# A change to a kernel

A Trainium2 kernel in Tile for eight cores. Each change is traced through the code before it is run; then its result is given, and at the end why.

## The inputs

From the reference program:

~~~python
D_MODEL = 1024
BATCH = 1
SEQ = 1024
DEPTH = 1
CHUNK = 128
SG_HEADS = 8
SG_WIDTH = D_MODEL
SG_HEAD_DIM = SG_WIDTH // SG_HEADS
CV_WIDTH = D_MODEL
CV_K = 31
FFN_DIM = 2816
FFN_K = 3
EPS = 1e-6
IN_COLS = 2 * SG_WIDTH + 2 * CV_WIDTH + 2 * D_MODEL
kernel_name = "hybrid_gmlp_conformer_convffn_encoder"
_drawn_inputs = setup_float32
def setup_float32(seed: int = 0) -> dict:
    key = jax.random.key(0)
    ks = jax.random.split(key, 20)
    f32 = jnp.float32
    L, D = DEPTH, D_MODEL
    def nrm(k, shape, scale):
        return jax.random.normal(k, shape, f32) * scale
    return {
        "x": jax.random.normal(ks[0], (BATCH, SEQ, D), f32),
        "norm1_g": 1.0 + nrm(ks[1], (L, D), 0.02),
        "w_in": nrm(ks[2], (L, D, IN_COLS), D ** -0.5),
        "sg_ln_g": 1.0 + nrm(ks[3], (L, SG_WIDTH), 0.02),
        "sg_ln_b": nrm(ks[4], (L, SG_WIDTH), 0.02),
        "sg_w": nrm(ks[5], (L, SG_HEADS, CHUNK, CHUNK), CHUNK ** -0.5),
        "sg_b": 1.0 + nrm(ks[6], (L, SG_HEADS, CHUNK), 0.1),
        "w_a_out": nrm(ks[7], (L, SG_WIDTH, D), SG_WIDTH ** -0.5),
        "cv_dw_w": nrm(ks[8], (L, CV_K, CV_WIDTH), CV_K ** -0.5),
        "cv_dw_b": nrm(ks[9], (L, CV_WIDTH), 0.02),
        "cv_ln_g": 1.0 + nrm(ks[10], (L, CV_WIDTH), 0.02),
        "cv_ln_b": nrm(ks[11], (L, CV_WIDTH), 0.02),
        "w_b_out": nrm(ks[12], (L, CV_WIDTH, D), CV_WIDTH ** -0.5),
        "w_o": nrm(ks[13], (L, D, D), D ** -0.5),
        "norm2_g": 1.0 + nrm(ks[14], (L, D), 0.02),
        "w_up": nrm(ks[15], (L, D, 2 * FFN_DIM), D ** -0.5),
        "ffn_dw_w": nrm(ks[16], (L, FFN_K, FFN_DIM), FFN_K ** -0.5),
        "ffn_dw_b": nrm(ks[17], (L, FFN_DIM), 0.02),
        "w_down": nrm(ks[18], (L, FFN_DIM, D), FFN_DIM ** -0.5),
        "final_g": 1.0 + nrm(ks[19], (D,), 0.02),
    }
def setup_float32(seed=0):
    import zlib
    import numpy as np
    out = dict(_drawn_inputs(seed))
    spreads = {}
    factors = {'norm1_g': 3.482,
     'sg_ln_g': 8.0,
     'sg_ln_b': 8.0,
     'cv_dw_b': 18.937,
     'cv_ln_g': 62.352,
     'cv_ln_b': 64.0,
     'norm2_g': 12.288,
     'ffn_dw_b': 16.894,
     'final_g': 8.047,
     'sg_b': 3.819}
    for name, (base, spread) in spreads.items():
        noise = np.random.default_rng([zlib.crc32(name.encode()), seed]).standard_normal(out[name].shape)
        drawn = base * np.exp(spread * noise) if base else spread * noise
        out[name] = __import__('jax').numpy.asarray(drawn.astype(out[name].dtype))
    for name, factor in factors.items():
        out[name] = (out[name] * factor).astype(out[name].dtype)
    return out
def setup_inputs():
    return {k: jnp.asarray(v).astype(jnp.bfloat16) for k, v in setup_float32(0).items()}
~~~

## The kernel

This version passes the check below. Lines that stand in the diff are not repeated here, as marked.

~~~python
from contextlib import ExitStack
import concourse.bass as bass
import concourse.tile as tile
from concourse import mybir
from concourse.masks import make_identity
from concourse.replica_groups import get_cc_xor_peer_info
BF = mybir.dt.bfloat16
F32 = mybir.dt.float32
ACT = mybir.ActivationFunctionType
OP = mybir.AluOpType
ALL = ("core_a", "core_b", "hbm")
GROUPS = [list(range(8))]
P = 128
EPS = 1e-6
MB = [128, 128, 96]
def input_shard_spec():
    return {
        "cv_dw_w": (None, None, ALL),
        "cv_dw_b": (None, ALL),
# ... lines 20 to 25 stand in the diff
    out = outs[0]
    V, A, G, PE, SP = nc.vector, nc.scalar, nc.gpsimd, nc.tensor, nc.sync
    pid = SP.partition_id()
    with ExitStack() as ctx:
        sb = ctx.enter_context(tc.sbuf_pool(name="sb", bufs=1))
        ov = ctx.enter_context(tc.sbuf_pool(name="ov", bufs=1))
        rot = ctx.enter_context(tc.sbuf_pool(name="rot", bufs=2))
        ps = ctx.enter_context(tc.psum_pool(name="ps", bufs=6))
        pst = ctx.enter_context(tc.psum_pool(name="pst", bufs=2))
        ET = mybir.EngineType
        ctx.enter_context(tc.manual_schedule(engines={ET.PE, ET.Activation, ET.DVE, ET.SP, ET.Pool}))
        def after(dma, ins):
            tc.add_manual_dep(
                dma.ins,
                ins.ins.name,
                mybir.DependencyInfo(mybir.DependencyClass.Sync, mybir.DependencyReason.DATA),
                reason="pace",
            )
        def T(shape, dt, name):
            return sb.tile(list(shape), dt, name=name)
        def O(shape, dt, name, kb):
            return ov.tile(list(shape), dt, name=name, offset=int(kb * 1024))
        def MM(shape=(P, 512)):
            return ps.tile(list(shape), F32, tag="mm", name="mm")
        def TP():
            return pst.tile([P, 4, P], BF, tag="tp", name="tp")
        nrecv = T([P, 8, 1024], BF, "nrecv")
        uvrecv = T([P, 8, 256], BF, "uvrecv")
        grecv = T([P, 8, 256], BF, "grecv")
# ... lines 55 to 64 stand in the diff
        g1 = T([P, 8], BF, "g1")
        SP.dma_start(out=g1[:], in_=ins["norm1_g"][0].rearrange("(k p) -> p k", p=P))
        win_ag = O([P, 8, 2, P], BF, "win_ag", 0)
        win_uv = O([P, 8, 256], BF, "win_uv", 4)
        win_gg = O([P, 8, 256], BF, "win_gg", 8)
        def wslice(c0, n, k0, k1):
            return w_in[0, k0 * P : k1 * P, bass.ds(pid * n + c0, n)].rearrange("(k p) c -> p k c", p=P)
        for k0 in (0, 4):
            for gi, c0 in ((1, 3072), (0, 2048)):
                SP.dma_start(out=win_ag[:, k0 : k0 + 4, gi, :], in_=wslice(c0, 128, k0, k0 + 4))
        taps = T([32, P], BF, "taps")
        G.memset(taps[:], 0.0)
        SP.dma_start(out=taps[0:31, :], in_=ins["cv_dw_w"][0])
        cvb = T([P, 1], BF, "cvb")
        SP.dma_start(out=cvb[:], in_=ins["cv_dw_b"].rearrange("o c -> c o"))
        warm = T([P, 512], BF, "warm")
        V.memset(warm[:], 0.0)
        wact = T([P, 1], F32, "wact")
        V.memset(wact[:], 0.0)
        A.activation(wact[:], wact[:], ACT.Gelu_apprx_tanh)
        ident = T([P, P], BF, "ident")
        make_identity(nc, ident[:])
        mhalf = T([P, 1], F32, "mhalf")
        G.memset(mhalf[:], -0.5)
        ones = T([P, P], BF, "ones")
        G.memset(ones[:], 1.0)
        identf = T([P, P], F32, "identf")
        V.tensor_copy(identf[:], ident[:])
        onesf = T([P, P], F32, "onesf")
        G.memset(onesf[:], 1.0)
        hT = O([P, 1056], BF, "hT", 26.5)
        G.memset(hT[:, 0:15], 0.0)
        G.memset(hT[:, 1039:1056], 0.0)
        def warmup(n):
            pm = MM()
# ... lines 100 to 106 stand in the diff
                s = sems.pop()
                n = cc.remote_dma_broadcast_einops(dst, src, remote_sem=s, **kw)
                cc.wait_inc(s, n, acquire=[dst])
            def a2a(dst, src):
                send(dst, src, rearrange="R p S f -> S p R f")
            def ag(dst, src):
                send(dst, src, repeat="R p f -> S p R f")
            def rstd(ssq, n):
                t = rot.tile([P, 1], F32, name="rs_t")
                if n == 2:
                    G.tensor_scalar(t[:], ssq[:, 0:1], ssq[:, 1:2], EPS, OP.add, OP.add)
                else:
                    G.tensor_scalar(t[:], ssq[:, 0:1], EPS, None, OP.add)
                r = rot.tile([P, 1], F32, name="rs_r")
                G.tensor_tensor(r[:], t[:], mhalf[:], OP.pow)
                return r
            def sumsq(src, dst):
                junk = rot.tile([P, 512], BF, name="junk")
                A.activation(junk[:], src, ACT.Square, scale=1.0 / 32, accum_out=dst)
            nsend = T([P, 8, P], BF, "nsend")
            nfl = nsend[:].rearrange("p a b -> p (a b)")
            def transposes(src, h):
                tp = TP()
                for k in range(4):
                    PE.transpose(tp[:, k, :], src[:, (h * 4 + k) * P : (h * 4 + k + 1) * P], ident[:])
                return tp
            def send_T(src, g, k0, k1):
                tp = TP()
                for k in range(k0, k1):
                    PE.transpose(tp[:, k - k0, :], src[:, k * P : (k + 1) * P], ident[:])
                e = V.tensor_tensor(
                    nsend[:, k0:k1, :],
                    tp[:, 0 : k1 - k0, :],
                    g[:, k0:k1].unsqueeze(2).to_broadcast([P, k1 - k0, P]),
                    OP.mult,
                )
                sl = slice(k0 * P, k1 * P)
                ag(nrecv[:, :, sl], nfl[:, sl])
                return e
            def send_row(r, dst):
                pr = pst.tile([1, P], F32, tag="tp", name="pr")
                PE.matmul(pr[:], r[:], identf[:], start=True, stop=True)
                rs = rot.tile([1, 2, P], BF, name="rs_row")
                V.tensor_copy(rs[:, 0, :], pr[:])
                e = V.tensor_tensor(rs[:, 1, :], pr[:], rs[:, 0, :], OP.subtract)
                ag(dst[:].rearrange("o r a t -> o r (a t)"), rs[:].rearrange("o a t -> o (a t)"))
                return e
            Rb = T([P, 1024], F32, "Rb")
            def bcast_row(row):
                for t in range(2):
                    pr = pst.tile([P, 512], F32, tag="tp", name="prb")
                    for a in range(2):
                        m = PE.matmul(
                            pr[:].rearrange("p (r t) -> p r t", r=4),
                            ones[0:1, :],
                            row[:, t * 4 : (t + 1) * 4, a, :],
                            start=(a == 0),
                            stop=(a == 1),
                        )
                    A.copy(Rb[:, t * 512 : (t + 1) * 512], pr[:])
                return m
            nr = nrecv[:].rearrange("p r (k t) -> p r k t", k=8)
            warmup(10)
            ss1 = T([P, 2], F32, "ss1")
            sumsq(xo[:, 0:512], ss1[:, 0:1])
            junkv = rot.tile([P, 512], BF, name="junk")
            V.scalar_tensor_tensor(
                junkv[:], xo[:, 512:1024], 1.0 / 1024, xo[:, 512:1024], OP.mult, OP.mult, accum_out=ss1[:, 1:2]
            )
            r1 = rstd(ss1, 2)
            nn = T([P, 1024], BF, "nn")
            V.tensor_scalar(nn[:, 0:512], xo[:, 0:512], r1[:], None, OP.mult)
            A.activation(nn[:, 512:1024], xo[:, 512:1024], ACT.Copy, scale=r1[:])
            for p in PIECES:
                send_T(nn, g1, *p)
            wsc = MM((P, 4, 8))
            for b in range(4):
                for j in range(4):
                    PE.matmul(
                        wsc[32 * j : 32 * j + 32, b, :],
                        taps[:, 32 * b : 32 * b + 32],
                        ident[0:32, 8 * j : 8 * j + 8],
                        start=True,
                        stop=True,
                        tile_position=(0, 32 * j),
                    )
            e4 = T([P, 32], BF, "e4")
            for j in range(4):
                G.tensor_copy(e4[32 * j : 32 * j + 32, :], ident[32 * j : 32 * j + 32, 32 * j : 32 * j + 32])
            cw = T([P, 32, 32], BF, "cw")
            V.scalar_tensor_tensor(
                cw[:],
                e4[:].unsqueeze(1).to_broadcast([P, 32, 32]),
                0.5,
                wsc[:].rearrange("p b i -> p (b i)").unsqueeze(2).to_broadcast([P, 32, 32]),
                OP.mult,
                OP.mult,
            )
            warmup(1)
            agmm = []
            acc = {(gi, t): MM() for t in range(2) for gi in (1, 0)}
            for k in range(8):
                for (gi, t), pm in acc.items():
                    m = PE.matmul(
                        pm[:].rearrange("p (r t) -> p r t", r=4),
                        win_ag[:, k, gi, :],
                        nr[:, t * 4 : (t + 1) * 4, k, :],
                        start=(k == 0),
                        stop=(k == 7),
                    )
                    agmm.append(m)
            for k0 in (0, 4):
                d = SP.dma_start(out=win_uv[:, k0 : k0 + 4, :], in_=wslice(0, 256, k0, k0 + 4))
                if k0 == 0:
                    after(d, agmm[4])
            for k0 in (0, 4):
                d = SP.dma_start(out=win_gg[:, k0 : k0 + 4, :], in_=wslice(4096, 256, k0, k0 + 4))
            sgw = O([P, 8, P], BF, "sgw", 20.5)
            SP.dma_start(out=sgw[:], in_=ins["sg_w"][0].rearrange("h i j -> i h j"))
            sgb = T([P, 8], BF, "sgb")
            SP.dma_start(out=sgb[:], in_=ins["sg_b"][0].rearrange("h i -> i h"))
            gB, bB = O([P, 1024], BF, "gB", 22.5), O([P, 1024], BF, "bB", 24.5)
            SP.dma_start(out=gB[:], in_=ins["sg_ln_g"].broadcast_to([P, 1024]))
            SP.dma_start(out=bB[:], in_=ins["sg_ln_b"].broadcast_to([P, 1024]))
            cg, cb, g2 = (T([P, 8], BF, n) for n in ("cg", "cb", "g2"))
            for t, n in ((cg, "cv_ln_g"), (cb, "cv_ln_b"), (g2, "norm2_g")):
                SP.dma_start(out=t[:], in_=ins[n][0].rearrange("(k p) -> p k", p=P))
            wa, wb, wo = (T([P, 8, 1024], BF, n) for n in ("wa", "wb", "wo"))
            def load_rows(w, name):
                v = ins[name][0].rearrange("(r p) c -> p r c", p=P)
                first = None
                for r in range(8):
                    for i in range(2):
                        sl = slice(i * 512, (i + 1) * 512)
                        d = SP.dma_start(out=w[:, r, sl], in_=v[:, r, sl])
                        first = first or d
# ... lines 243 to 249 stand in the diff
                )
            for j in range(4):
                for b in range(4):
                    (SP if b % 2 else G).dma_start(
                        out=X[32 * j : 32 * j + 32, b, 0:1031],
                        in_=hT[32 * b : 32 * b + 32, 8 * j : 8 * j + 1031],
                    )
            load_rows(wa, "w_a_out")
            load_rows(wb, "w_b_out")
            load_rows(wo, "w_o")
            wup = T([P, 8, 704], BF, "wup")
            for k0 in range(0, 8, 2):
                for i in range(2):
                    SP.dma_start(
                        out=wup[:, k0 : k0 + 2, i * 352 : (i + 1) * 352],
                        in_=ins["w_up"][0, k0 * P : (k0 + 2) * P, bass.ds(pid * 352 + i * 2816, 352)].rearrange(
                            "(k p) c -> p k c", p=P
                        ),
                    )
            fw, fb = T([P, 3, 3], BF, "fw"), T([P, 3], BF, "fb")
            G.memset(fw[:, 2, :], 0.0)
            G.memset(fb[:, 2:3], 0.0)
            for b in range(3):
# ... lines 273 to 297 stand in the diff
            sgbf = T([P, 8], F32, "sgbf")
            V.tensor_copy(sgbf[:], sgb[:])
            cgh, cbh = T([P, 8], F32, "cgh"), T([P, 8], F32, "cbh")
            V.tensor_scalar(cgh[:], cg[:], 0.5, None, OP.mult)
            V.tensor_scalar(cbh[:], cb[:], 0.5, None, OP.mult)
            def natural(w, c):
                pm = MM((P, 256))
                for k in range(8):
                    PE.matmul(pm[:], nr[:, c, k, :], w[:, k, :], start=(k == 0), stop=(k == 7))
                return pm
            uvsend = O([P, 8, 256], BF, "uvsend", 30.75)
# ... lines 309 to 314 stand in the diff
                for i in range(8):
                    for b in range(4):
                        PE.matmul(
                            pc[32 * b : 32 * b + 32, :],
                            cw[:, b * 8 + i, :],
                            X[:, b, i + t * 512 : i + t * 512 + 512],
                            start=(i == 0),
                            stop=(i == 7),
                            tile_position=(0, 32 * b),
                        )
                sl = slice(t * 4, t * 4 + 4)
                pv = pc[:].rearrange("p (s t) -> p s t", s=4)
# ... lines 327 to 333 stand in the diff
            pstat = MM((P, 8, 2))
            for s in range(8):
                PE.matmul(pstat[:, s, 0:1], csend[:, s, :], ones[:, 0:1], start=True, stop=True)
                PE.matmul(pstat[:, s, 1:2], csq[:, s, :], ones[:, 0:1], start=True, stop=True)
            ssend = T([P, 8, 2], F32, "ssend")
            V.tensor_copy(ssend[:], pstat[:])
            a2a(srecv[:], ssend[:])
            gate(1)
            gate(2)
            gate(3)
            st, mv = T([P, 2, 6], F32, "st"), T([P, 2], F32, "mv")
            vr = uvrecv[:].rearrange("p a b -> p (a b)")
            for i in range(2):
# ... lines 347 to 359 stand in the diff
                for j in range(4):
                    h = i * 4 + j
                    PE.matmul(
                        pm[:, j * P : (j + 1) * P], wsT[:, h, :], vn[:, h * P : (h + 1) * P], start=True, stop=True
                    )
                pmx.append(pm)
            tot, sm = T([P, 2], F32, "tot"), T([P, 4], F32, "sm")
            V.tensor_reduce(tot[:], srecv[:].rearrange("p r f -> p f r"), mybir.AxisListType.X, OP.add)
            V.tensor_scalar(sm[:, 0:2], tot[:], 1.0 / 1024, None, OP.mult)
            V.tensor_tensor(sm[:, 2:3], sm[:, 0:1], sm[:, 0:1], OP.mult)
            V.tensor_tensor(sm[:, 3:4], sm[:, 1:2], sm[:, 2:3], OP.subtract)
            V.tensor_scalar(sm[:, 3:4], sm[:, 3:4], 0.0, None, OP.max)
            rc = rstd(sm[:, 3:4], 1)
            for h in range(8):
                if h == 3:
                    dgs = T([P, 2, P], F32, "dgs")
                    V.tensor_scalar(dgs[:, 0, :], identf[:], rc[:], None, OP.mult)
                    V.tensor_scalar(dgs[:, 1, :], dgs[:, 0, :], sm[:, 0:1], None, OP.mult)
                sl = slice(h * P, (h + 1) * P)
                V.scalar_tensor_tensor(
                    sgu[:, sl], pmx[h // 4][:, (h % 4) * P : (h % 4 + 1) * P], sgbf[:, h : h + 1], vr[:, sl], OP.add, OP.mult
                )
            gate(6)
            gate(7)
            a2a(grecv[:], gsend[:])
            def evac(tp, dst, h, eng=V):
                if eng is A:
# ... lines 387 to 400 stand in the diff
                    grecv[:, first + i * 2 : first + (i + 1) * 2, :],
                    1.0,
                    pm[:].rearrange("p (r c) -> p r c", r=2),
                    OP.add,
                    OP.mult,
                )
            pya = [MM(), MM()]
            for i, h in ((0, 0), (1, 0), (0, 1), (1, 1)):
                for r in range(h * 4, h * 4 + 4):
                    PE.matmul(
                        pya[i][:], sguT[:, r, :], wa[:, r, i * 512 : (i + 1) * 512], start=(r == 0), stop=(r == 7)
                    )
            cn, ct, cy = (O([P, 8, P], BF, n, kb) for n, kb in (("cn", 26.5), ("ct", 28.75), ("cy", 30.75)))
            sT = csq
            m1 = O([P, 1024], F32, "m1", 20.5)
            mg = vn
            mT = sguT
            for q in range(2):
                sl = slice(q * 4, q * 4 + 4)
                V.tensor_tensor(cn[:, sl, :], crecv[:, sl, :], rb[:, 0:1, :].to_broadcast([P, 4, P]), OP.mult)
                V.tensor_tensor(cn[:, sl, :], cn[:, sl, :], rb[:, 1:2, :].to_broadcast([P, 4, P]), OP.subtract)
                for r in range(q * 4, q * 4 + 4):
                    A.activation(ct[:, r, :], cn[:, r, :], ACT.Tanh, bias=cbh[:, r : r + 1], scale=cgh[:, r : r + 1])
                    G.tensor_scalar(cy[:, r, :], cn[:, r, :], cgh[:, r : r + 1], cbh[:, r : r + 1], OP.mult, OP.add)
            for q in range(2):
                for r in range(q * 4, q * 4 + 4, 2):
                    V.scalar_tensor_tensor(
                        sT[:, r : r + 2, :], ct[:, r : r + 2, :], 1.0, cy[:, r : r + 2, :], OP.add, OP.mult
                    )
                gated(pya[q], q, 0, m1[:, q * 512 : (q + 1) * 512])
            w2 = wup[:].rearrange("p k (two c) -> p k two c", two=2)
            w2a = O([P, 8, 2, 64], BF, "w2a", 32.75)
            for gv in range(2):
                G.tensor_copy(w2a[:, :, gv, :], w2[:, :, gv, 256:320])
            pyb = [MM(), MM()]
            pho = [MM(), MM()]
            def wb_mm(i, r0, r1):
                for r in range(r0, r1):
                    PE.matmul(
                        pyb[i][:], sT[:, r, :], wb[:, r, i * 512 : (i + 1) * 512], start=(r == 0), stop=(r == 7)
                    )
            def wo_mm(i, r0, r1):
                for r in range(r0, r1):
                    PE.matmul(
                        pho[i][:], mT[:, r, :], wo[:, r, i * 512 : (i + 1) * 512], start=(r == 0), stop=(r == 7)
                    )
            def merge(i):
                sl = slice(i * 512, (i + 1) * 512)
                m2 = rot.tile([P, 512], F32, name="f4", bufs=4)
                gated(pyb[i], i, 4, m2[:])
                V.tensor_tensor(mg[:, sl], m2[:], m1[:, sl], OP.add)
            wb_mm(0, 0, 8)
            merge(0)
            wb_mm(1, 0, 6)
            evac(transposes(mg, 0), mT, 0, A)
            wb_mm(1, 6, 8)
            merge(1)
            wo_mm(0, 0, 4)
            wo_mm(1, 0, 3)
# ... lines 460 to 466 stand in the diff
            def hq(q):
                sl = slice(q * 256, (q + 1) * 256)
                V.scalar_tensor_tensor(
# ... lines 470 to 477 stand in the diff
            send_T(hb, g2f, 0, 1)
            send_T(hb, g2f, 1, 2)
            wo_mm(1, 7, 8)
            hq(2)
            hq(3)
            send_T(hb, g2f, 2, 4)
            hfull(1)
            hfull(0)
            send_T(hb, g2f, 4, 6)
            send_T(hb, g2f, 6, 8)
# ... lines 488 to 493 stand in the diff
            def up(accs, c0, ks, hook=None):
                for k in ks:
                    for (b, t), pm in accs.items():
                        m = MB[b]
                        PE.matmul(
                            pm[:m].rearrange("p (r t) -> p r t", r=4),
                            wup[:, k, c0 + b * P : c0 + b * P + m],
                            nr[:, t * 4 : (t + 1) * 4, k, :],
                            start=(k == 0),
                            stop=(k == 7),
                        )
            gT = [O([P, 1026], BF, f"gT{b}", 34.75 + 2.25 * b) for b in range(3)]
            for b in range(3):
                G.memset(gT[b][:, 0:1], 0.0)
                G.memset(gT[b][:, 1025:1026], 0.0)
            def gate_out(accs):
                for (b, t), pm in accs.items():
                    m = MB[b]
                    sl = slice(t * 512, (t + 1) * 512)
                    V.tensor_tensor(gT[b][:m, 1 + t * 512 : 1 + (t + 1) * 512], pm[:m], Rb[:m, sl], OP.mult)
# ... lines 514 to 528 stand in the diff
                A.activation(
                    ac[:m],
                    gT[b][:m, 1 + t * 512 : 513 + t * 512],
                    ACT.Identity,
                    bias=fbf[:m, b : b + 1],
                    scale=fwf[:m, b, 1:2],
                )
            def tap02(b, t):
                m = MB[b]
                o = t * 512
# ... lines 539 to 563 stand in the diff
                    PE.matmul(
                        pA[t][:].rearrange("p (r t) -> p r t", r=4),
                        w2a[:, k, :, :].rearrange("p a b -> p (a b)"),
                        nr[:, t * 4 : (t + 1) * 4, k, :],
                        start=(k == 0),
                        stop=(k == 7),
                    )
            pB = MM()
            for k in range(8):
                for j in range(4):
                    gv, t = divmod(j, 2)
                    PE.matmul(
                        pB[32 * j : 32 * j + 32].rearrange("p (r t) -> p r t", r=4),
                        w2[:, k, gv, 320:352],
                        nr[:, t * 4 : (t + 1) * 4, k, :],
                        start=(k == 0),
# ... lines 580 to 595 stand in the diff
                    gT[2][64:96, 1 + t * 512 : 1 + (t + 1) * 512],
                    pB[32 * t : 32 * t + 32],
# ... lines 598 to 685 stand in the diff
~~~

## The check

Each version is built for the chip and then run in the instruction-level simulator with its race detector on. The run must end, and the outputs must be finite and agree with the reference within bounds. A version can fail by a data race, a semaphore race, a deadlock, NaN or inf, wrong values, a read of memory that it has not written, or a refusal by the build. The simulator fills memory that was never written with NaN and refuses most reads of bytes that still belong to an earlier tile. Tile gives a tile its slot at its first write; tiles of one tag take their slots in the order in which the code first writes them, while other ready work may be reordered; a deadlock over slots is found when the kernel is built.

## Change 1, to the kernel above

~~~diff
--- before.py
+++ after.py
@@ -20,6 +20,8 @@
         "ffn_dw_w": (None, None, ALL),
         "ffn_dw_b": (None, ALL),
         "x": (None, ALL, None),
+        "w_down": (None, None, "core_a"),
+        "final_g": ("core_a",),
     }
 def kernel(tc: tile.TileContext, ins: dict, outs: list) -> None:
     nc = tc.nc
@@ -55,10 +57,11 @@
         crecv = T([P, 8, P], BF, "crecv")
         srecv = T([P, 8, 2], F32, "srecv")
         rrow = T([1, 8, 2, P], BF, "rrow")
-        arecv = [T([P, 8, P], BF, f"arecv{b}") for b in range(3)]
-        r3recv = T([P, 8], F32, "r3recv")
-        G.memset(r3recv[:], 0.0)
-        recvs = [nrecv, r3recv, uvrecv, grecv, crecv, srecv, rrow, *arecv]
+        arecv = {(b, t): T([P, 8, P], BF, f"arecv{b}{t}") for b in range(3) for t in range(2)}
+        res = T([P, 2, 513], F32, "res")
+        fin = T([P, 8, 516], BF, "fin")
+        V.memset(fin[:], 0.0)
+        recvs = [nrecv, uvrecv, grecv, crecv, srecv, rrow, res, fin, *arecv.values()]
         w_in = ins["w_in"]
         xo = T([P, 1024], BF, "xo")
         SP.dma_start(out=xo[:], in_=ins["x"][0])
@@ -100,7 +103,7 @@
             for _ in range(n):
                 PE.matmul(pm[:], warm[:, 0:P], warm[:], start=True, stop=True)
         PIECES = [(0, 1), (1, 2), (2, 4), (4, 6), (6, 8)]
-        nsems = 2 * len(PIECES) + 1 + 4 + 3 + 12
+        nsems = 2 * len(PIECES) + 1 + 4 + 6 + 1 + 4
         with tc.collective(replica_groups=GROUPS, shared_outs=[t[:] for t in recvs], sems=nsems) as cc:
             sems = list(cc.sems)
             def send(dst, src, **kw):
@@ -243,7 +246,7 @@
                 return first
             X = O([P, 4, 1032], BF, "X", 12)
             for t in range(2):
-                tg = rot.tile([P, 512], BF, name="tg", bufs=4)
+                tg = rot.tile([P, 512], BF, name="tg")
                 A.activation(tg[:], acc[1, t][:], ACT.Tanh, scale=0.5)
                 V.scalar_tensor_tensor(
                     hT[:, 15 + t * 512 : 15 + (t + 1) * 512], tg[:], 1.0, acc[0, t][:], OP.add, OP.mult
@@ -273,25 +276,16 @@
                 m = MB[b]
                 SP.dma_start(out=fw[:m, b, :], in_=ins["ffn_dw_w"][0, :, b * P : b * P + m].rearrange("k c -> c k"))
                 SP.dma_start(out=fb[:m, b : b + 1], in_=ins["ffn_dw_b"][:, b * P : b * P + m].rearrange("o c -> c o"))
-            fg = T([P, 1024], BF, "fg")
-            SP.dma_start(out=fg[:], in_=ins["final_g"][:].unsqueeze(0).broadcast_to([P, 1024]))
-            wd = [T([P, 8, 1024], BF, "wd0"), wa, None]
+            fg = T([P, 512], BF, "fg")
+            SP.dma_start(out=fg[:], in_=ins["final_g"][:].unsqueeze(0).broadcast_to([P, 512]))
+            wd = [T([P, 8, 512], BF, "wd0"), T([P, 8, 512], BF, "wd1"), None]
             wdv = ins["w_down"][0].rearrange("(r f) c -> f r c", r=8)
             def load_wd(b, r0=0, r1=8):
                 ds = []
                 for r in range(r0, r1):
-                    for i in range(2):
-                        sl = slice(i * 512, (i + 1) * 512)
-                        d = SP.dma_start(out=wd[b][: MB[b], r, sl], in_=wdv[b * P : b * P + MB[b], r, sl])
-                        ds.append(d)
+                    ds.append(SP.dma_start(out=wd[b][: MB[b], r, :], in_=wdv[b * P : b * P + MB[b], r, :]))
                 return ds[0]
-            load_wd(0, 0, 3)
-            wsT = O([P, 8, P], BF, "wsT", 28.75)
-            for h in range(2):
-                tp = TP()
-                for k in range(4):
-                    PE.transpose(tp[:, k, :], sgw[:, h * 4 + k, :], ident[:])
-                V.tensor_copy(wsT[:, h * 4 : h * 4 + 4, :], tp[:])
+            load_wd(0, 0, 6)
             g2f = T([P, 8], F32, "g2f")
             V.tensor_copy(g2f[:], g2[:])
             fwf, fbf = T([P, 3, 3], F32, "fwf"), T([P, 3], F32, "fbf")
@@ -309,6 +303,12 @@
             for c in range(8):
                 A.activation(uvsend[:, c, :], natural(win_uv, c)[:], ACT.Gelu_apprx_tanh)
             a2a(uvrecv[:], uvsend[:])
+            wsT = O([P, 8, P], BF, "wsT", 28.75)
+            for h in range(2):
+                tp = TP()
+                for k in range(4):
+                    PE.transpose(tp[:, k, :], sgw[:, h * 4 + k, :], ident[:])
+                V.tensor_copy(wsT[:, h * 4 : h * 4 + 4, :], tp[:])
             csend, csq = T([P, 8, P], BF, "csend"), T([P, 8, P], BF, "csq")
             for t in range(2):
                 pc = MM()
@@ -327,7 +327,7 @@
                 A.activation(csend[:, sl, :], pv, ACT.Identity, bias=cvb[:, 0:1])
                 V.tensor_tensor(csq[:, sl, :], csend[:, sl, :], csend[:, sl, :], OP.mult)
             a2a(crecv[:], csend[:])
-            gsend = T([P, 8, 256], BF, "gsend")
+            gsend = O([P, 8, 256], BF, "gsend", 0)
             def gate(c):
                 A.activation(gsend[:, c, :], natural(win_gg, c)[:], ACT.Tanh, scale=0.5)
             gate(0)
@@ -347,13 +347,13 @@
                 V.bn_stats(st[:, i, :], vr[:, 1024 + i * 512 : 1536 + i * 512])
             V.bn_aggr(mv[:], st[:])
             rv = rstd(mv[:, 1:2], 1)
-            vn = T([P, 1024], BF, "vn")
+            vn = O([P, 1024], BF, "vn", 4)
             V.tensor_scalar(vn[:], vr[:, 1024:2048], mv[:, 0:1], rv[:], OP.subtract, OP.mult)
             V.tensor_tensor(vn[:], vn[:], gB[:], OP.mult)
             V.tensor_tensor(vn[:], vn[:], bB[:], OP.add)
             gate(4)
             gate(5)
-            sgu = T([P, 1024], BF, "sgu")
+            sgu = O([P, 1024], BF, "sgu", 6)
             pmx = []
             for i in range(2):
                 pm = MM()
@@ -387,14 +387,14 @@
                     A.copy(dst[:, h * 4 : h * 4 + 4, :], tp[:])
                 else:
                     V.tensor_copy(dst[:, h * 4 : h * 4 + 4, :], tp[:])
-            sguT = T([P, 8, P], BF, "sguT")
+            sguT = O([P, 8, P], BF, "sguT", 14)
             evac(transposes(sgu, 0), sguT, 0, A)
             pb = MM((P, 2, P))
             PE.matmul(pb[:], onesf[:], dgs[:], start=True, stop=True)
             rb = T([P, 2, P], BF, "rb")
             V.tensor_copy(rb[:], pb[:])
             evac(transposes(sgu, 1), sguT, 1, A)
-            wd[2] = O([P, 8, 1024], BF, "wd2", 0)
+            wd[2] = O([P, 8, 512], BF, "wd2", 0)
             def gated(pm, i, first, dst):
                 V.scalar_tensor_tensor(
                     dst.rearrange("p (r c) -> p r c", r=2),
@@ -460,7 +460,7 @@
             evac(transposes(mg, 1), mT, 1, A)
             wo_mm(1, 3, 4)
             wo_mm(0, 4, 8)
-            hh = O([P, 1024], F32, "hh", 26.5)
+            hx = O([P, 2, 513], F32, "hx", 26.5)
             hb = sgu
             ss2 = T([P, 2], F32, "ss2")
             halves = [slice(i * 512, (i + 1) * 512) for i in range(2)]
@@ -470,8 +470,8 @@
                     hb[:, sl], pho[q // 2][:, (q % 2) * 256 : (q % 2 + 1) * 256], 0.5, xo[:, sl], OP.mult, OP.add
                 )
             def hfull(i):
-                V.scalar_tensor_tensor(hh[:, halves[i]], pho[i][:], 0.5, xo[:, halves[i]], OP.mult, OP.add)
-                sumsq(hh[:, halves[i]], ss2[:, i : i + 1])
+                V.scalar_tensor_tensor(hx[:, i, 0:512], pho[i][:], 0.5, xo[:, halves[i]], OP.mult, OP.add)
+                sumsq(hx[:, i, 0:512], ss2[:, i : i + 1])
             hq(0)
             hq(1)
             wo_mm(1, 4, 7)
@@ -488,6 +488,7 @@
             r2 = rstd(ss2, 2)
             r2k = T([P, 1], F32, "r2k")
             G.tensor_copy(r2k[:], r2[:])
+            G.tensor_copy(hx[:, :, 512:513], r2[:].unsqueeze(1).to_broadcast([P, 2, 1]))
             warmup(1)
             V.tensor_copy(fwf[:], fw[:])
             V.tensor_copy(fbf[:], fb[:])
@@ -514,15 +515,31 @@
             g01 = {(b, t): MM() for b in range(2) for t in range(2)}
             up(g01, 0, range(0, 3))
             row = send_row(r2k, rrow)
-            after(load_wd(0, 3, 8), row)
+            after(load_wd(0, 6, 8), row)
             load_wd(1)
             load_wd(2)
+            rsem = sems.pop()
+            for arm in tc.SwitchCoreId([ET.Pool]):
+                rank = arm.logical % 8
+                ph = rank // 4
+                mate = get_cc_xor_peer_info(arm.logical, 4, node_id_4=arm.node_id_4)
+                cc.remote_dma(
+                    res[:, ph, :],
+                    hx[:, 1 - ph, :],
+                    remote_sem=rsem,
+                    pid=mate.peer_pid,
+                    routing_id=mate.peer_routing_id,
+                    dma_engine_mask=mate.peer_dma_mask,
+                )
+                G.tensor_copy(res[:, ph, :], hx[:, ph, :])
+                cc.wait_inc(rsem, bin(mate.peer_dma_mask).count("1"), acquire=[res[:, 1 - ph, :]])
             up(g01, 0, range(3, 7))
             bcast_row(rrow)
             up(g01, 0, range(7, 8))
-            gate_out({k: v for k, v in g01.items() if k[0] == 0})
-            asends = [rot.tile([P, 8, P], BF, name="asend", bufs=3) for b in range(3)]
-            acs, ges, pvs = {}, {}, {}
+            gate_out(g01)
+            asends = {(b, t): O([P, 8, P], BF, f"asend{b}{t}", 8 + 2 * (b * 2 + t)) for b in range(3) for t in range(2)}
+            ge = {(b, t): O([P, 512], BF, f"ge{b}{t}", 20.5 + b * 2 + t) for b in range(3) for t in range(2)}
+            acs, pvs = {}, {}
             def tap1(b, t):
                 m = MB[b]
                 ac = acs[b, t] = rot.tile([P, 512], F32, name="f4", bufs=4)
@@ -539,25 +556,21 @@
                 ac = acs[b, t]
                 V.scalar_tensor_tensor(ac[:m], gT[b][:m, o : 512 + o], fwf[:m, b, 0:1], ac[:m], OP.mult, OP.add)
                 V.scalar_tensor_tensor(ac[:m], gT[b][:m, 2 + o : 514 + o], fwf[:m, b, 2:3], ac[:m], OP.mult, OP.add)
-                ge = ges[b, t] = rot.tile([P, 512], BF, name="tg", bufs=4)
-                A.activation(ge[:m], ac[:m], ACT.Gelu_apprx_tanh)
-            def conv(b):
-                tap1(b, 0)
-                tap1(b, 1)
-                tap02(b, 0)
-                tap02(b, 1)
+                A.activation(ge[b, t][:m], ac[:m], ACT.Gelu_apprx_tanh)
             def times_val(b, t, rows, pv):
                 V.tensor_tensor(
-                    asends[b][rows, t * 4 : (t + 1) * 4, :],
-                    ges[b, t][rows].rearrange("p (s t) -> p s t", s=4),
+                    asends[b, t][rows, 0:4, :],
+                    ge[b, t][rows].rearrange("p (s t) -> p s t", s=4),
                     pv.rearrange("p (s t) -> p s t", s=4),
                     OP.mult,
                 )
-            def values(b):
-                for t in range(2):
-                    pvs[b, t] = MM()
-                    up({(b, t): pvs[b, t]}, 352, range(8))
-            values(0)
+            def exchange(b, t):
+                m = MB[b]
+                V.tensor_copy(asends[b, t][:m, 4:8, :], asends[b, t][:m, 0:4, :])
+                a2a(arecv[b, t][:m], asends[b, t][:m])
+            def values(b, t):
+                pvs[b, t] = MM()
+                up({(b, t): pvs[b, t]}, 352, range(8))
             pA = [MM(), MM()]
             for t in range(2):
                 for k in range(8):
@@ -580,16 +593,18 @@
                         stop=(k == 7),
                         tile_position=(0, 32 * j),
                     )
-            values(1)
-            conv(0)
-            gate_out({k: v for k, v in g01.items() if k[0] == 1})
-            for t in range(2):
-                times_val(0, t, slice(0, P), pvs[0, t][:])
-            a2a(arecv[0][:], asends[0][:])
+            values(0, 0)
+            values(1, 0)
+            values(0, 1)
+            values(1, 1)
+            for b, t in ((0, 0), (1, 0)):
+                tap1(b, t)
+                tap02(b, t)
             for t in range(2):
                 sl = slice(t * 512, (t + 1) * 512)
                 V.tensor_tensor(gT[2][0:64, 1 + t * 512 : 1 + (t + 1) * 512], pA[t][0:64], Rb[0:64, sl], OP.mult)
-            conv(1)
+            tap1(0, 1)
+            tap02(0, 1)
             for t in range(2):
                 sl = slice(t * 512, (t + 1) * 512)
                 V.tensor_tensor(
@@ -598,88 +613,110 @@
                     Rb[32 * t : 32 * t + 32, sl],
                     OP.mult,
                 )
-            conv(2)
-            for t in range(2):
-                times_val(1, t, slice(0, P), pvs[1, t][:])
-            a2a(arecv[1][:], asends[1][:])
-            for t in range(2):
+            def third(t):
                 times_val(2, t, slice(0, 64), pA[t][64:128])
                 times_val(2, t, slice(64, 96), pB[64 + 32 * t : 96 + 32 * t])
-            a2a(arecv[2][:96], asends[2][:96])
-            cols = [(0, 512), (512, 768), (768, 1024)]
-            py = [MM((P, c1 - c0)) for c0, c1 in cols]
-            for b in (0, 1, 2):
-                m = MB[b]
-                for i, (c0, c1) in enumerate(cols):
+                exchange(2, t)
+            def whole(b, t):
+                times_val(b, t, slice(0, P), pvs[b, t][:])
+                exchange(b, t)
+            for t in range(2):
+                tap1(2, t)
+                tap02(2, t)
+                if t == 0:
+                    tap1(1, 1)
+                    tap02(1, 1)
+            third(0)
+            whole(0, 0)
+            third(1)
+            whole(1, 0)
+            whole(0, 1)
+            whole(1, 1)
+            land = [fin, nrecv]
+            cols = [(0, 256), (256, 512)]
+            def ssv(t):
+                return land[t][:, :, 512:516].bitcast(F32)
+            def down(t, i):
+                c0, c1 = cols[i]
+                py = MM((P, c1 - c0))
+                order = (2, 0, 1)
+                for b in order:
+                    m = MB[b]
                     for r in range(8):
                         PE.matmul(
-                            py[i][:],
-                            arecv[b][:m, r, :],
+                            py[:],
+                            arecv[b, t][:m, r, :],
                             wd[b][:m, r, c0:c1],
-                            start=(b == 0 and r == 0),
-                            stop=(b == 2 and r == 7),
+                            start=(b == order[0] and r == 0),
+                            stop=(b == order[-1] and r == 7),
                         )
-            ss3 = T([P, 4], F32, "ss3")
-            hf = m1
-            for i, (c0, c1) in enumerate(cols):
-                V.scalar_tensor_tensor(hh[:, c0:c1], py[i][:], r2k[:], hh[:, c0:c1], OP.mult, OP.add)
+                y = rot.tile([P, 512], F32, name="f4", bufs=4)
+                V.scalar_tensor_tensor(y[:, 0:256], py[:], res[:, t, 512:513], res[:, t, c0:c1], OP.mult, OP.add)
                 junk = rot.tile([P, 512], BF, name="junk")
                 A.activation(
-                    junk[:, 0 : c1 - c0], hh[:, c0:c1], ACT.Square, scale=1.0 / 32, accum_out=ss3[:, i : i + 1]
-                )
-                dst = nfl if i == 0 else hf
-                V.tensor_tensor(dst[:, c0:c1], hh[:, c0:c1], fg[:, c0:c1], OP.mult)
+                    junk[:, 0:256], y[:, 0:256], ACT.Square, scale=1.0 / 32, accum_out=ssv(t)[:, 0, i : i + 1]
+                )
+                V.tensor_tensor(land[t][:, 0, c0:c1], y[:, 0:256], fg[:, c0:c1], OP.mult)
             def peers_of(arm):
                 rank = arm.logical % 8
                 return rank, [
                     get_cc_xor_peer_info(arm.logical - rank + r, r, node_id_4=arm.node_id_4) for r in range(1, 8)
                 ]
-            def collect(arm, dst, src, sem):
+            def give(arm, t, i, sem):
                 rank, peers = peers_of(arm)
+                c0, c1 = cols[i]
+                c1 += 4 * i
                 if rank:
                     me = peers[rank - 1]
                     cc.remote_dma(
-                        dst(rank, rank + 1),
-                        src,
-                        remote_sem=sem[rank // 2],
+                        land[t][:, rank, c0:c1].bitcast(F32),
+                        land[t][:, 0, c0:c1].bitcast(F32),
+                        remote_sem=sem,
                         pid=me.peer_pid,
                         routing_id=me.peer_routing_id,
                         dma_engine_mask=me.peer_dma_mask,
                     )
-                else:
-                    for j in range(4):
-                        rs = [r for r in (2 * j, 2 * j + 1) if r]
-                        n = sum(bin(peers[r - 1].peer_dma_mask).count("1") for r in rs)
-                        cc.wait_inc(sem[j], n, acquire=[dst(rs[0], rs[-1] + 1)])
-            def slot(i):
-                return lambda r0, r1: nrecv[:, r0:r1, halves[i]]
-            fsem = [[sems.pop() for _ in range(4)] for _ in range(3)]
+            def take(arm, t, i, sem):
+                rank, peers = peers_of(arm)
+                c0, c1 = cols[i]
+                c1 += 4 * i
+                if not rank:
+                    n = sum(bin(p.peer_dma_mask).count("1") for p in peers)
+                    cc.wait_inc(sem, n, acquire=[land[t][:, 1:8, c0:c1]])
+                elif t and i:
+                    G.memset(land[t][:, 1:8, 512:516], 0.0)
+            def factors(t):
+                s2 = rot.tile([P, 4, 2], F32, name="s2")
+                G.tensor_tensor(s2[:], ssv(t)[:, 0:4, :], ssv(t)[:, 4:8, :], OP.add)
+                s1 = rot.tile([P, 4], F32, name="s1")
+                G.tensor_tensor(s1[:], s2[:, :, 0], s2[:, :, 1], OP.add)
+                G.tensor_scalar(s1[:], s1[:], EPS, None, OP.add)
+                r3 = rot.tile([P, 4], F32, name="r3")
+                G.tensor_tensor(r3[:], s1[:], mhalf[:].to_broadcast([P, 4]), OP.pow)
+                return r3
+            def finish(t, r3):
+                v = land[t][:, :, 0:512].rearrange("p (h c) d -> p c h d", h=2)
+                for c in range(4):
+                    if c % 2:
+                        A.activation(v[:, c], v[:, c], ACT.Copy, scale=r3[:, c : c + 1])
+                    else:
+                        V.tensor_scalar(v[:, c], v[:, c], r3[:, c : c + 1], None, OP.mult)
+                    r0 = (4 * t + c) * P
+                    SP.dma_start(out=out[0, r0 : r0 + P, :].rearrange("p (h d) -> p h d", h=2), in_=v[:, c])
+            fsem = {(t, i): sems.pop() for t in range(2) for i in range(2)}
+            for i in range(2):
+                down(0, i)
+                for arm in tc.SwitchCoreId([ET.Pool]):
+                    give(arm, 0, i, fsem[0, i])
+            down(1, 0)
             for arm in tc.SwitchCoreId([ET.Pool]):
-                collect(arm, slot(0), nfl[:, halves[0]], fsem[0])
-            s01 = rot.tile([P, 1], F32, name="rs_s")
-            G.tensor_tensor(s01[:], ss3[:, 0:1], ss3[:, 1:2], OP.add)
-            t3 = rot.tile([P, 1], F32, name="rs_t")
-            G.tensor_scalar(t3[:], ss3[:, 2:3], s01[:], EPS, OP.add, OP.add)
-            r3 = T([P, 1], F32, "r3")
-            G.tensor_tensor(r3[:], t3[:], mhalf[:], OP.pow)
-            A.activation(nfl[:, halves[1]], hf[:, halves[1]], ACT.Copy, scale=r3[:])
+                give(arm, 1, 0, fsem[1, 0])
+                for i in range(2):
+                    take(arm, 0, i, fsem[0, i])
+            finish(0, factors(0))
+            down(1, 1)
             for arm in tc.SwitchCoreId([ET.Pool]):
-                collect(arm, lambda r0, r1: r3recv[:, r0:r1], r3[:], fsem[1])
-                collect(arm, slot(1), nfl[:, halves[1]], fsem[2])
-            own = T([P, 512], BF, "own")
-            V.tensor_scalar(own[:], nfl[:, halves[0]], r3[:], None, OP.mult)
-            SP.dma_start(out=out[0, 0:P, halves[0]], in_=own[:])
-            SP.dma_start(out=out[0, 0:P, halves[1]], in_=nfl[:, halves[1]])
-            ranks = [(1, 2), (2, 4), (4, 6), (6, 8)]
-            def rows_out(i, r0, r1):
-                SP.dma_start(
-                    out=out[0, r0 * P : r1 * P, halves[i]].rearrange("(r p) d -> p r d", p=P),
-                    in_=nrecv[:, r0:r1, halves[i]],
-                )
-            for rs in ranks:
-                for r in range(*rs):
-                    v = nrecv[:, r, halves[0]]
-                    V.tensor_scalar(v, v, r3recv[:, r : r + 1], None, OP.mult)
-                rows_out(0, *rs)
-            for rs in ranks:
-                rows_out(1, *rs)
+                give(arm, 1, 1, fsem[1, 1])
+                for i in range(2):
+                    take(arm, 1, i, fsem[1, i])
+            finish(1, factors(1))
~~~

### Trace

1. The hunks, in order.
 - The spec shards `w_down` columns and `final_g` by `core_a`.
 - `r3recv` goes. `arecv` becomes six tiles by (b, t). `res` [128,2,513] F32 and `fin` [128,8,516] BF are added as shared buffers.
 - `nsems` changes. Tag `tg` drops to 2 buffers.
 - `fg` and `wd` narrow to 512 columns, and `wd1` becomes its own tile.
 - `wsT` is built later. `gsend`, `vn`, `sgu` and `sguT` move into the overlay at 0, 4, 6 and 14 KiB. `wd2` shrinks.
 - `hh` becomes `hx` [128,2,513], with `r2` in column 512.
 - A mate exchange fills `res` with `rsem`.
 - `asend` and `ge` become overlay tiles at 8 to 20 and 20.5 to 26.5 KiB.
 - Values, convolution and exchange are split by t. The down projection yields half the columns for two token blocks, and rank 0 gathers into `fin` and `nrecv`.

2. Semaphores: does 2*5+1+4+6+1+4 = 26 match the pops? `send_T` runs five times for each norm (10), `send_row` once, and `a2a` on `uvrecv`, `crecv`, `srecv` and `grecv` (4). Then come six `exchange` calls, `rsem`, and four in `fsem`. That makes 26.

3. Meaning of the split. `exchange` copies `asends[..., 0:4, :]` into 4:8, so destination S receives token block 4t + S%4. With `core_a` as the top bit of the rank, S holds column half S//4 of `w_down` and `final_g`. Rank 5 thus handles blocks 1 and 5, half 1. The mesh lies outside the printed lines; `ALL` lists `core_a` first, which fits `ph = rank // 4`.

4. Residual. Rank 5 has ph = 1. It copies `hx[:, 1, :]` to `res[:, 1, :]`, which is block 5, half 1. It sends `hx[:, 0, :]` to `res[:, 1, :]` of rank 1, which needs block 5, half 0. Rank 1 sends `hx[:, 1, :]` into `res[:, 0, :]` of rank 5. Column 512 carries the token's `r2`, written by `G.tensor_copy(hx[:, :, 512:513], ...)` before the send. The local and remote slices are disjoint, and each core sends before it waits, so the pair cannot block each other. `rsem` receives increments from one sender only.

5. Overlay. Does a new tile land on bytes still read?
 - `gsend` 0-4 covers `win_ag`, last read in the `acc` matmuls.
 - `vn` 4-6 and `sgu` 6-8 cover `win_uv`, last read by `natural(win_uv, 7)`.
 - `sguT` 14-16 lies in X (12 to 20.06), last read by the `pc` matmuls.
 - `wd2` is 8*512*2 = 8 KiB, 0-8, over `gsend`, `mg` and `hb`. Its first write is `load_wd(2)`, after the last `send_T(hb, ...)`.
 - `asend` 8-20 covers `win_gg`, X and `mT`, whose last reads are `gate(7)`, the convolution and `wo_mm(1, 7, 8)`.
 - `ge` ends at 26.5, where `hx` begins. `m1` (20.5-24.5) is last read in `merge(1)`, since `hf = m1` is gone.
 - `hx` is 4104 bytes, up to 30.51, over `cn` and `ct`, both already consumed: `cn` by `ct` and `cy`, `ct` by `sT`.
 - `wsT` at 28.75 is still written before `pmx` reads it and before `ct` takes the bytes; `sgw` lives until `m1`.

6. Space. Added: 6144 for `arecv`, 4104 for `res`, 8256 for `fin`. Removed: `gsend`, `vn`, `sgu` and `sguT` 10240, rotating `asend` 6144, `tg` 2048, `fg` 1024, `own` 1024. `wd0` loses 8192 and `wd1` gains it. The sum shrinks by about 2 KB.

7. PSUM slots. Six `mm` banks serve `g01` (4), `pA` (2), `pB` and four value tiles. `gate_out(g01)` frees four, which go to `pB`, `pvs00`, `pvs10` and `pvs01`. `values(1, 1)` is then the seventh live tile and needs `pA[0]`. Can `pA[0]` be freed without it? Its last reader is `third(0)`, which needs `ge[2, 0]`, `pA` and `pB`, all from earlier PE work. VectorE up to there reads no `pvs` tile. So PE stalls and resumes. `f4` holds four, and each `ac` is dead after its Gelu, which is issued right after its taps. No cycle.

8. Halos. `tap02(1, 0)` reads `gT[1]` up to column 513, which belongs to t=1; `gate_out(g01)` now writes both halves first. `gT[2]` gets both t halves from `pA` and `pB` before `tap1(2, 0)`.

9. Remote writes into rank 0's `nrecv`. Could rank 3 write while rank 0 still multiplies from it? Rank 3's `give(arm, 1, 0, ...)` follows `down(1, 0)`, which reads `arecv[b, 1]` slot r=0 for b = 2, 0, 1. Slot 0 of `arecv[1, 1]` needs rank 0's `values(1, 1)`, the last PE reader of `nrecv`. The Trainium skill's tensor-engine page states that matmuls complete in program order, so all earlier readers are done too. `fin` is memset before the collective opens, and each of its slots receives once.

10. Gather counts. For each (t, i) the seven peers raise one semaphore, and rank 0 waits for the sum of all seven masks; no subset can meet it. With i=1 the slice is 256:516, so the four BF elements holding two F32 sums travel along. Row pitch 1032 bytes and offset 1024 are multiples of 4, so the F32 views are aligned. Both sums of slot 0 are written by `accum_out` before `give` with i=1.

11. Other ranks' junk. They also run `factors`. In `fin`, slots 1-7 are zeros from the memset. In `nrecv`, columns 512:516 hold old BF data, which as F32 could be negative under the power; `G.memset(land[t][:, 1:8, 512:516], 0.0)` on nonzero ranks removes that before `factors(1)`. Finite values times at most 1000 stay finite.

12. `finish` scales `land[t]` in place, including slot 0, which is the source of `give` on ranks 1-7. Could VectorE overwrite it while the remote read runs? The removed code used a separate `own`, so this write-after-read is new. It is an ordinary tile access after a traced DMA read of the same tile, and write-after-read on tiles is tracked. How that reaches through the core switch and the bitcast view is not in the printed lines.

13. Result indexing. `"p (h c) d -> p c h d"` with h=2 gives rank h*4+c, so `v[:, c]` is block 4t+c with both halves. `s2` adds ranks 0:4 to 4:8, `s1` adds both i. Four partial mean squares give the full row, and `fg` is already multiplied in. Output row (4t+c)*128 is right.

14. Operands. GpSimd touches only SBUF in `factors`. `scalar_tensor_tensor` in `down` has one PSUM tensor input. The accumulator output is F32. `wd[b][:m]` matches `arecv[b, t][:m]`, with 96 rows for b=2.

15. Weighing. No fault is established. The riskiest new accesses are the in-place scaling of step 12, left to the tracking of tile reads, and the writes into `nrecv`, closed by the `arecv[b, t][:m, r, :]` matmul at r=0. The forecast is a pass, with a data race on the gather's source as the main remaining doubt.

Verdict before the run: it passes the check (chance of passing: 73 in 100).

### Result

The version passed the check.

## Why change 1 passed

A near version read memory that it had not written, or went out of bounds:

~~~text
concourse.bass_interp.WorkerFailure: Worker process crashed during simulation: 2 (exit code 1), 3 (exit code 1), 4 (exit code 1), 5 (exit code 1), 6 (exit code 1), 8 (exit code 1)
Worker 2 raised RuntimeError: Attempt to read data for sbuf tensor fin_126 (id: 19) accessed memory that's partially uninitialized
(The other workers' errors are in this exception's `raised`, and on stderr.)
~~~

From that version to this one:

~~~diff
--- before.py
+++ after.py
@@ -61,4 +61,5 @@
         res = T([P, 2, 513], F32, "res")
         fin = T([P, 8, 516], BF, "fin")
+        V.memset(fin[:], 0.0)
         recvs = [nrecv, uvrecv, grecv, crecv, srecv, rrow, res, fin, *arecv.values()]
         w_in = ins["w_in"]
@@ -669,6 +670,6 @@
                     me = peers[rank - 1]
                     cc.remote_dma(
-                        land[t][:, rank, c0:c1],
-                        land[t][:, 0, c0:c1],
+                        land[t][:, rank, c0:c1].bitcast(F32),
+                        land[t][:, 0, c0:c1].bitcast(F32),
                         remote_sem=sem,
                         pid=me.peer_pid,
@@ -683,4 +684,6 @@
                     n = sum(bin(p.peer_dma_mask).count("1") for p in peers)
                     cc.wait_inc(sem, n, acquire=[land[t][:, 1:8, c0:c1]])
+                elif t and i:
+                    G.memset(land[t][:, 1:8, 512:516], 0.0)
             def factors(t):
                 s2 = rot.tile([P, 4, 2], F32, name="s2")
~~~

All eight cores run `finish(0, factors(0))`, but in the printed code only rank 0 receives the gather. On ranks 1 to 7, `give` pushes slot 0 away and `down` writes only `land[t][:, 0, ...]`. Nothing else fills slots 1:8 of their `fin`.

`factors(0)` nevertheless reads `ssv(0)[:,0:4,:]` and `ssv(0)[:,4:8,:]`, and `finish(0, ...)` scales every `v[:, c]`. `V.memset(fin[:], 0.0)`, issued before the collective opens, gives those bytes a value.

The near version lacks that line. The `bitcast(F32)` on the pushes, which also differs, moves the same bytes and fills no further slot. The message of worker 2, the only one printed, says that a read of `fin_126` met memory that is "partially uninitialized". The exception lists workers 2, 3, 4, 5, 6 and 8 as crashed; likely worker 1 is rank 0, whose slots 1:8 are filled by its peers and covered by `acquire=[land[t][:, 1:8, c0:c1]]`. Why worker 7 is not listed is not shown. `cc.wait_inc` executes nothing itself: on rank 0 the later reads of the acquired slots wait for the count, while on the other ranks the join of the arms pads the count, so their reads go ahead although nothing was pushed to them. The message does not name the reading instruction; the likely first one is the add of `s2`. The deciding rule is the check's refusal to read unwritten memory.

`nrecv` needs no such initialisation, because the `send_T` pushes wrote all its columns. Its columns 512:516 hold old BF16 data on ranks 1 to 7, and as F32 these could make `OP.pow` give NaN. `G.memset(land[t][:, 1:8, 512:516], 0.0)` clears them first. A run without that line alone: not run.

On a chip. No chip run of this version is shown, and a pass in the simulator leaves that open.

The trace in hindsight. The forecast was right. Step 11 decided it: "In `fin`, slots 1-7 are zeros from the memset", with the `nrecv` columns cleared by the second memset.

Step 9 is false in "each of its slots receives once": on rank 0 each of slots 1 to 7 of `fin` receives two pushes, columns 0:256 under `fsem[0, 0]` and 256:516 under `fsem[0, 1]`. Step 10 is false for `nrecv` in "Row pitch 1032 bytes": that is `fin` (516*2); `nrecv` has 1024*2 = 2048, still a multiple of 4.

Step 12 rested on unseen tracking; the result settles for the simulator that its detector reported no race there. Step 3's rank order rested on a mesh that is not printed; the passing values support it.

To carry over. When a gather fills a buffer on one rank but every rank runs the code that reads it, list for each rank who writes every slot before the first read, and check that reinterpreted old bytes are cleared.
